# A change to a kernel

A Trainium2 kernel in raw Bass. Each change is traced through the code before it is run; then its result is given, and at the end why.

## The inputs

From the reference program:

~~~python
D_MODEL = 1024
BATCH = 1
SEQ = 256
DEPTH = 1
EPS = 1e-6
ROPE_THETA = 500000.0
ROPE_FRACTION = 4
ROT_HEAD_DIM = 64
ROPE_DIM = ROT_HEAD_DIM // ROPE_FRACTION
Q_BLOCK = 128
MAX_POS_OFFSET = 2048
DA_HEADS = 4
DA_QK_DIM = 64
DA_V_DIM = 2 * DA_QK_DIM
DA_WIDTH = DA_HEADS * DA_V_DIM
DS_HEADS = 8
DS_KV_HEADS = 2
DS_HEAD_DIM = 64
DS_WIDTH = DS_HEADS * DS_HEAD_DIM
IDX_HEADS = 8
IDX_DIM = 64
TOPK_MAX = 256
MEM_TOKENS = 256
MEM_HEADS = 4
MEM_HEAD_DIM = 128
MEM_WIDTH = MEM_HEADS * MEM_HEAD_DIM
PEER_HEADS = 8
PEER_N_KEYS = 128
PEER_N_EXPERTS = PEER_N_KEYS * PEER_N_KEYS
PEER_QUERY_DIM = 128
PEER_HALF = PEER_QUERY_DIM // 2
PEER_TOPK = 16
PEER_CHUNK = 128
DA_Q_COLS = DA_HEADS * 2 * DA_QK_DIM
DA_K_COLS = DA_HEADS * 2 * DA_QK_DIM
DA_V_COLS = DA_WIDTH
DS_Q_COLS = DS_WIDTH
DS_K_COLS = DS_KV_HEADS * DS_HEAD_DIM
DS_V_COLS = DS_KV_HEADS * DS_HEAD_DIM
IX_Q_COLS = IDX_HEADS * IDX_DIM
IX_K_COLS = IDX_DIM
IX_W_COLS = IDX_HEADS
GATE_COLS = 2 * D_MODEL
def setup_inputs(seed=0):
    out = dict(first_inputs(seed))
    for name, value in second_inputs(seed + 1).items():
        if name != "x":
            out[name + "_2"] = value
    return out
def setup_inputs(seed=0):
    import zlib
    import numpy as np
    out = dict(_drawn_inputs(seed))
    spreads = {}
    factors = {'da_subln_g': 3.205,
     'gate_bias': 5.436,
     'norm_mem_g': 8.0,
     'mem_kv_norm_g': 6.952,
     'norm_ffn_g': 2.803,
     'ffn_conv_b_2': 8.0,
     'ple_gate_norm_2': 5.828,
     'rw_a0_2': 4.268,
     'rw_k_k_2': 3.586,
     'rw_k_a_2': 2.727,
     'rw_ln_w_2': 3.106,
     'rw_ln_b_2': 8.0,
     'mla_q_norm_2': 8.0,
     'mla_kv_norm_2': 4.988}
    for name, (base, spread) in spreads.items():
        noise = np.random.default_rng([zlib.crc32(name.encode()), seed]).standard_normal(out[name].shape)
        drawn = base * np.exp(spread * noise) if base else spread * noise
        out[name] = __import__('jax').numpy.asarray(drawn.astype(out[name].dtype))
    for name, factor in factors.items():
        out[name] = (out[name] * factor).astype(out[name].dtype)
    return out
~~~

## The kernel

This version passes the check below. Parts that the changes do not touch are left out, as marked.

~~~python
import math
from contextlib import ExitStack, contextmanager
import numpy as np
import concourse.bass as bass
from concourse import mybir
F32 = mybir.dt.float32
I32 = mybir.dt.int32
U32 = mybir.dt.uint32
F32R = mybir.dt.float32r
ALU = mybir.AluOpType
ACT = mybir.ActivationFunctionType
AX = mybir.AxisListType.X
P = 128
T = 256
TT = T // P
# ... lines 16 to 22 left out
RING = 4
# ... lines 24 to 31 left out
L = 64
# ... lines 33 to 37 left out
N_KEYS = 128
PH = 8
PK = 16
# ... lines 41 to 58 left out
CONST_AT = {c: i for i, c in enumerate(CONSTS)}
# ... lines 60 to 92 left out
class Counter:
    def __init__(self, sem):
        self.sem, self.base, self.total = sem, 0, 0
# ... lines 96 to 98 left out
    def at(self, n):
        return self.base + n
# ... lines 101 to 110 left out
        self.source, self.sem, self.value = source, sem, value
# ... lines 112 to 124 left out
        self.at, self.until, self.banks = None, None, ()
# ... lines 126 to 151 left out
        self.place, self.gate, self.conv, self.taps, self.bias = place, gate, conv, taps, bias
class Unit:
    def __init__(self, mode, at, place, chunks, tile, count, block, source):
        self.mode, self.at, self.place, self.chunks = mode, at, place, chunks
        self.tile, self.count, self.block, self.source = tile, count, block, source
        self.end = (block + chunks * count) // HALF
class Kernel:
# ... lines 159 to 163 left out
        self.hn = sb("hn", [P, DC, T])
# ... lines 165 to 169 left out
        self.side = sb("side", [P, 6 * P])
        self.by_row = sb("by_row", [P, 2 * TT])
        self.small = sb("small", [P, 512])
        self.bank = [ctx.enter_context(nc.psum_tensor(f"bank{i}", [P, 512], F32)) for i in range(8)]
# ... lines 174 to 176 left out
        self.used = ctx.enter_context(nc.semaphore("weights_used"))
# ... lines 178 to 186 left out
    def room(self, floats, chunks=0):
        self.rooms += 1
        with self.nc.sbuf_tensor(f"arena{self.rooms}", [P, floats], F32) as self.arena:
# ... lines 190 to 196 left out
    def pairs(self, chunks):
        self.rooms += 1
        shape = [P, chunks, T]
        with self.nc.sbuf_tensor(f"a_high{self.rooms}", shape, F32R) as self.a_high, \
                self.nc.sbuf_tensor(f"a_low{self.rooms}", shape, F32R) as self.a_low:
# ... lines 202 to 208 left out
    def chain(self, eng, name):
# ... lines 210 to 212 left out
        def link(ins):
            ins.then_inc(c.up(), 1)
            eng.wait_ge(c.sem, c.total)
        return link
    def param(self, name, chunk=0):
        at = PARAM_AT[name] + chunk
# ... lines 219 to 221 left out
    def at(self, first, chunks, width=T):
        return self.arena[:, first:first + chunks * width].rearrange("p (c t) -> p c t", c=chunks)
# ... lines 224 to 233 left out
    def send(self, sp, g, at, source, it=0, turn=0):
        if g >= RING:
            sp.wait_ge(self.low, it * (2 * turn) + 2 * (g - RING + 1))
# ... lines 237 to 264 left out
    def split_high(self, act, h, it=0, turn=0):
        g = h // 2
        act.wait_ge(self.landed[g % RING], it * (8 * turn // RING) + self.landings(g))
        if h >= SLOTS:
            act.wait_ge(self.used, it * turn + (h - SLOTS + 1))
        self.nc.scalar.activation(self.w_high[:, h % SLOTS, :], self.raw(h), ACT.Copy)\
            .then_inc(self.high, 1)
    def split_low(self, dve, h, it=0, turn=0):
        dve.wait_ge(self.high, it * turn + (h + 1))
# ... lines 274 to 282 left out
        at = slice((n % HALF) * P, (n % HALF + 1) * P)
# ... lines 284 to 288 left out
        at = slice((n % HALF) * P, (n % HALF + count) * P)
# ... lines 290 to 295 left out
    def products(self, jobs, gated=None, also=None, bring=None, after=None, whole=None, beside=None,
# ... lines 297 to 343 left out
        rows = sorted({normed(u) for u, unit in enumerate(units)
# ... lines 345 to 350 left out
        room, prior, latest = {}, {}, {}
# ... lines 352 to 399 left out
        for source, at, chunks, start, _ in sources:
            duties += [(max(start - AHEAD, s0) + c // HALF, 0, "input", (source, c, at + c))
                       for c in range(chunks)]
        for i, (_, start, u) in enumerate(norms):
# ... lines 404 to 436 left out
        with nc.Block(no_gpsimd_drain=True) as block:
            @block.sync
            def _(sp):
                if bring is not None:
                    sp.dma_start(bring[0], bring[1]).then_inc(self.fetched.up(16), 16)
                self.stream(sp, last)
                if also_landed is not None:
                    sp.wait_ge(also_landed[0], also_landed[1])
            @block.tensor
            def _(pe):
# ... lines 447 to 479 left out
                for u, unit in enumerate(units):
                    if u == first_row:
# ... lines 482 to 488 left out
                        if rows:
                            ins.then_inc(turned.up(), 1)
# ... lines 491 to 543 left out
            def _(act):
# ... lines 545 to 548 left out
                for _, _, kind, what in duties:
# ... lines 550 to 567 left out
                    elif kind == "gate":
                        nc.scalar.activation(gates[:, what, :], gates[:, what, :], ACT.Sigmoid,
                                             bias=self.param("gate_bias", what)).then_inc(opened.up(), 1)
# ... lines 571 to 606 left out
                    elif kind == "gated":
                        u, phase = what
                        if phase == 1:
# ... lines 610 to 612 left out
                            for i in range(2):
                                c = 2 * u + i
                                ins = nc.scalar.activation(
                                    gated.conv[:, u % 2, i, :], gated.gate[:, u % 2, i, :],
                                    ACT.Identity, scale=self.param(gated.taps[2], c),
                                    bias=self.param(gated.bias, c))
# ... lines 619 to 623 left out
                    elif kind == "unit" and owner(*what) == 0:
# ... lines 625 to 630 left out
                        scale = 1.0 if i is None else self.by_row[:, 2 * i + h:2 * i + h + 1]
                        nc.scalar.activation(half(u, h)[1], self.shaped(half(u, h)), ACT.Copy,
                                             scale=scale).then_inc(copied[0].up(), 1)
            @block.vector
            def _(dve):
# ... lines 636 to 638 left out
                for _, _, kind, what in duties:
# ... lines 640 to 720 left out
                    elif kind == "unit":
# ... lines 722 to 729 left out
                        if u == first_row and rows and h == 0:
                            dve.wait_ge(turned.sem, turned.at(1))
# ... lines 732 to 757 left out
    def gate_unit(self, dve, link, gated, u, phase, inverse, banks, end, scaled, tapped, convolved,
                  gelued, copied):
        nc = self.nc
        bank = [b[:, :].rearrange("p (c t) -> p c t", c=2) for b in banks]
        gate, conv = gated.gate[:, u % 2, :, :], gated.conv[:, u % 2, :, :]
        each = inverse.unsqueeze(1).broadcast_to([P, 2, T])
        if phase == 0:
            dve.wait_ge(self.used, end)
            nc.vector.tensor_tensor(gate, bank[0], each, ALU.mult).then_inc(scaled.up(), 1)
# ... lines 767 to 797 left out
            def _(act):
                for c in range(chunks):
                    if c >= 2:
                        act.wait_ge(sums.sem, sums.at(c - 1))
                    nc.scalar.activation(sq[:, c % 2, 0:tokens], source(c), ACT.Square)\
                        .then_inc(squares.up(), 1)
                act.wait_ge(mean.sem, mean.at(1))
                nc.scalar.activation(rs, rs, ACT.Sqrt).then_inc(root.up(), 1)
            @block.tensor
            def _(pe):
                for c in range(chunks):
                    pe.wait_ge(squares.sem, squares.at(c + 1))
                    nc.tensor.matmul(ps, self.const("ones"), sq[:, c % 2, 0:tokens], start=c == 0,
                                     stop=c == chunks - 1).then_inc(sums.up(), 1)
            @block.vector
            def _(dve):
                link = self.chain(dve, "dve")
                dve.wait_ge(sums.sem, sums.at(chunks))
                link(nc.vector.tensor_scalar(rs, ps, 1.0 / size, eps, ALU.mult, ALU.add))
                nc.vector.reciprocal(rs, rs).then_inc(mean.up(), 1)
                dve.wait_ge(root.sem, root.at(1))
                for c in range(chunks):
                    g = gain(c)
                    nc.vector.scalar_tensor_tensor(out=to(c), in0=source(c), scalar=g, in1=rs,
                                                   op0=ALU.mult, op1=ALU.mult)
    def load(self):
        loaded = self.counter("loaded")
        soon = 6
        with self.nc.Block(no_gpsimd_drain=True) as block:
            @block.sync
            def _(sp):
# ... lines 829 to 846 left out
                sp.wait_ge(loaded.sem, loaded.total)
    def rope_tables(self, b, at, lam=None):
# ... lines 849 to 855 left out
        turns = self.at(at + 4 * T, 2)
# ... lines 857 to 868 left out
            def _(sp):
                if lam is not None:
                    return
                sp.dma_start(raw, self.dram["positions"][:, b * T:(b + 1) * T])\
                    .then_inc(loaded.up(16), 16)
# ... lines 874 to 913 left out
            def _(pe):
                pe.wait_ge(got.sem, got.at(1))
                nc.tensor.matmul(self.bank[0][:, 0:T], self.consts[0:1, CONST_AT["ones"], :], row,
                                 start=True, stop=True).then_inc(spread.up(), 1)
                if lam is not None:
                    pe.wait_ge(dots.sem, dots.at(1))
                    nc.tensor.matmul(self.bank[1][:, 0:2], self.consts[0:1, CONST_AT["ones"], :],
                                     dot[:, 0:2], start=True, stop=True).then_inc(weights.up(), 1)
            @block.scalar
            def _(act):
                if lam is not None:
                    act.wait_ge(weights.sem, weights.at(1))
                    nc.scalar.activation(lam[:, 1:3], self.bank[1][:, 0:2], ACT.Exp)\
                        .then_inc(exps.up(), 1)
                act.wait_ge(angles.sem, angles.at(1))
                nc.scalar.activation(tables, tables, ACT.Sin)
    def rope(self, which, tiles):
        nc = self.nc
        turned, mixed, along = (self.counter(s) for s in ("turned", "mixed", "cosines_in"))
# ... lines 933 to 935 left out
        with nc.Block(no_gpsimd_drain=True) as block:
            @block.tensor
            def _(pe):
                for i, t in enumerate(tiles):
                    p = t.shape[0]
                    if i >= 8:
                        pe.wait_ge(mixed.sem, mixed.at(i - 7))
                    nc.tensor.matmul(self.bank[i % 8][0:p, 0:T], rot[0:p, 0:p], t, start=True,
                                     stop=True).then_inc(turned.up(), 1)
            @block.vector
            def _(dve):
                link = self.chain(dve, "dve")
                for i, t in enumerate(tiles):
                    p = t.shape[0]
                    dve.wait_ge(turned.sem, turned.at(i + 1))
                    part = scratch[0:p, i % 2, :]
                    nc.vector.tensor_tensor(part, self.bank[i % 8][0:p, 0:T], sin[0:p, :], ALU.mult)\
                        .then_inc(mixed.up(), 1)
                    dve.wait_ge(mixed.sem, mixed.at(i + 1))
                    dve.wait_ge(along.sem, along.at(i + 1))
                    link(nc.vector.tensor_tensor(t, t, part, ALU.add))
            @block.gpsimd
            def _(pool):
                for i, t in enumerate(tiles):
                    pool.wait_ge(turned.sem, turned.at(i + 1))
                    nc.gpsimd.tensor_tensor(t, t, cos[0:t.shape[0], :], ALU.mult)\
                        .then_inc(along.up(), 1)
    def attention_steps(self, tag, groups, work, kept, stat, places, fill=None, lam=None):
        nc = self.nc
        scored, scaled, expd, turned, held, mixed, normed, faced, done = (
# ... lines 966 to 977 left out
        apart = 1 if lam is not None else 2
        count = n + 7
        def scores(f):
            return self.bank[score_at[f % ahead]][:, 0:flat[f][2]]
        def turns(f):
            return self.bank[turn_at[f % deep]][:, 0:flat[f][2]]
        def pe_steps(pe):
            def score(f):
# ... lines 986 to 988 left out
                nc.tensor.matmul(scores(f), q, k, start=True, stop=True).then_inc(scored.up(), 1)
            def turn(f):
                pe.wait_ge(expd.sem, expd.at(f + 1))
                if f >= deep:
                    pe.wait_ge(held.sem, held.at(f - deep + 1))
                for j in range(flat[f][2] // P):
                    each = slice(j * P, (j + 1) * P)
                    ins = nc.tensor.transpose(turns(f)[:, each], sc[f % 4][:, each],
                                              self.const("ident"))
                ins.then_inc(turned.up(), 1)
            def mix(f):
                _, _, keys, _, _, values, bank, col = flat[f]
                pe.wait_ge(held.sem, held.at(f + 1))
                if f in starts and starts.index(f) >= apart:
                    pe.wait_ge(normed.sem, normed.at(starts.index(f) - apart + 1))
# ... lines 1004 to 1028 left out
        def dve_steps(dve):
            link = self.chain(dve, "dve")
            def scale(f):
                _, _, keys, factor, more, _, _, _ = flat[f]
                dve.wait_ge(scored.sem, scored.at(f + 1))
                if f >= 4:
                    dve.wait_ge(turned.sem, turned.at(f - 3))
# ... lines 1036 to 1038 left out
            def norm(g):
                units, _ = groups[g]
                heads = len(units) // 2 if lam is not None else len(units)
                each = slice(starts[g], ends[g])
# ... lines 1043 to 1047 left out
                if lam is None:
                    if g >= 2:
                        dve.wait_ge(faced.sem, faced.at(g - 1))
                    nc.vector.tensor_tensor(split(kept[g % 2]), split(self.bank[units[0][6]][:, :]),
                                            over(parts[:, each]), ALU.mult).then_inc(normed.up(), 1)
# ... lines 1053 to 1081 left out
        def act_steps(act):
            for i in range(count):
# ... lines 1084 to 1089 left out
                if 0 <= i - 2 < n:
                    f = i - 2
                    act.wait_ge(turned.sem, turned.at(f + 1))
                    if f >= 2:
                        act.wait_ge(mixed.sem, mixed.at(f - 1))
                    nc.scalar.activation(pt[f % 2][:, 0:flat[f][2]], turns(f), ACT.Copy)\
                        .then_inc(held.up(), 1)
# ... lines 1097 to 1103 left out
            def _(pe):
                for _ in steps.pe(pe):
                    pass
            @block.scalar
            def _(act):
                for _ in steps.act(act):
                    pass
            @block.vector
            def _(dve):
                for _ in steps.dve(dve):
                    pass
    def first_mixer(self):
        nc = self.nc
        x, hn = self.x, self.hn
# ... lines 1118 to 1123 left out
        at = 34 * T + TT * 6 * P
# ... lines 1125 to 1153 left out
                         self.attention_steps("ds", sparse, work, kept, stat, places))
        turned = Roped(lambda n, c: fm[:, n:n + c, :], 18, self.const("rot_1"), self.cos, self.sin,
                       self.at(68 * T, 8))
        beside.at, beside.banks = "gates", (0, 1)
# ... lines 1158 to 1172 left out
            def _(dve):
                nc.vector.tensor_tensor(mixed, mixed, both, ALU.add)
        self.products([("w_out", "fm", mixed, None)])
        self.memory(kmem, vm)
    def head_norm_steps(self, o, sq, size, to):
# ... lines 1178 to 1199 left out
        def dve_steps(dve):
            link = self.chain(dve, "dve")
            for i in range(5):
# ... lines 1203 to 1207 left out
                if i == 2:
                    dve.wait_ge(root.sem, root.at(1))
                    for b in range(TT):
                        part = heads[:, 4 * b:4 * b + 4, :]
# ... lines 1212 to 1224 left out
    def choose_steps(self, qi, ki, tm, sel, idx, best, bank):
# ... lines 1226 to 1233 left out
        part = lambda f: idx[:, 2 + 2 * (f % 2):4 + 2 * (f % 2), 0:keys(f)]
        scores = lambda f: self.bank[bank][:, 0:2 * keys(f)].rearrange("p (h s) -> p h s", h=2)
        total = lambda b: idx[:, b, 0:(b + 1) * P]
# ... lines 1237 to 1248 left out
        def act_steps(act):
            for f in range(count):
                if f < 8:
# ... lines 1252 to 1254 left out
                    nc.scalar.activation(part(f), scores(f), ACT.Relu).then_inc(relued.up(), 1)
# ... lines 1256 to 1310 left out
    def peer(self):
        with self.room(N_KEYS * T):
            with self.pairs(DC):
                self.peer_scores()
            with self.nc.sbuf_tensor("hot", [P, 2, 4, 4, P], F32) as hot:
                self.expert_weights(hot)
            with self.nc.sbuf_tensor("s_high", [P, SIDES, T], F32R) as s_high, \
                    self.nc.sbuf_tensor("s_low", [P, SIDES, T], F32R) as s_low:
                self.expert_sum(s_high, s_low)
    def peer_scores(self):
        nc = self.nc
        x, hn = self.x, self.hn
# ... lines 1323 to 1327 left out
        self.products([("peer_q", "fm", Normed(x, "norm_ffn_g"), lambda n, c: q[:, n:n + c, :])],
                      bring=(keys, self.dram["sub_keys"]), whole=hn)
        with nc.Block(no_gpsimd_drain=True) as block:
            @block.tensor
            def _(pe):
                pe.wait_ge(self.fetched.sem, self.fetched.total)
                for t in range(TT):
                    for c in range(2):
                        for h in range(PH):
                            r = 64 * c
                            ins = nc.tensor.matmul(
                                self.bank[4 * t + 2 * c + h // 4][:, (h % 4) * P:(h % 4 + 1) * P],
                                q[r:r + 64, h, t * P:(t + 1) * P], keys[r:r + 64, h, :],
                                start=True, stop=True)
                            if h % 4 == 3:
                                ins.then_inc(scored.up(), 1)
            @block.scalar
            def _(act):
                for b in range(8):
                    act.wait_ge(scored.sem, scored.at(b + 1))
                    nc.scalar.activation(sc[:, 4 * b:4 * b + 4, :],
                                         self.bank[b][:, :].rearrange("p (h k) -> p h k", h=4),
                                         ACT.Copy)
        self.expert_scores(sc, scratch + 32 * N_KEYS)
    def expert_scores(self, sc, at):
        nc = self.nc
        hn = self.hn
# ... lines 1355 to 1359 left out
        turns = N_KEYS // RING
# ... lines 1361 to 1364 left out
        with nc.Block(no_gpsimd_drain=True) as block:
            @block.sync
            def _(sp):
                with sp.Fori(0, turns - 2) as it:
                    for k in range(RING):
                        g = start + k
                        self.send(sp, g, g % RING, u[it * RING + (g - PEER_AT)], it, RING)
                self.sent += (turns - 2) * RING
                self.stream(sp, first + 2 * N_KEYS + AHEAD)
            @block.tensor
            def _(pe):
                def turn(it):
# ... lines 1377 to 1393 left out
                turn(0)
                with pe.Fori(1, turns) as it:
                    turn(it)
            @block.scalar
            def _(act):
                def turn(it):
                    for k in range(RING):
                        for i in range(2):
                            self.split_high(act, first + AHEAD + 2 * k + i, it, halves)
                        act.wait_ge(self.used, it * halves + (first + 2 * k + 2))
                        to = self.arena[:, bass.ds(it * (RING * T) + k * T, T)]
                        nc.scalar.activation(to, self.bank[k % 4][:, 0:T], ACT.Gelu)\
                            .then_inc(gelued.sem, 1)
                for c in range(DC):
                    nc.scalar.activation(self.a_high[:, c, :], hn[:, c, :], ACT.Copy)\
                        .then_inc(cut[0].up(), 1)
                with act.Fori(0, free_from) as it:
                    turn(it)
                act.wait_ge(chosen.sem, chosen.at(1))
                with act.Fori(free_from, turns) as it:
                    turn(it)
            @block.vector
            def _(dve):
                for c in range(DC):
                    dve.wait_ge(cut[0].sem, cut[0].at(c + 1))
                    nc.vector.tensor_tensor(self.a_low[:, c, :], hn[:, c, :],
                                            self.a_high[:, c, :].bitcast(F32), ALU.subtract)\
# ... lines 1421 to 1426 left out
                with dve.Fori(whole, turns) as it:
                    for h in range(halves):
                        self.split_low(dve, first + AHEAD + h, it, halves)
        gelued.total += N_KEYS
        self.split += 2 * N_KEYS
        self.taken += N_KEYS * BLK
    def choose_experts(self, dve, sc, at, chosen):
# ... lines 1434 to 1440 left out
        side = self.side.rearrange("p (n t s) -> p n t s", n=3, t=TT)
# ... lines 1442 to 1445 left out
        def best(four, every):
# ... lines 1447 to 1451 left out
            for rest in (0, 8):
                part = slice(rest, rest + 8)
                for values, scores, _ in four:
                    ins = nc.vector.max(out=scores[:, part], in_=values)
                    if scores is four[-1][1]:
                        link(ins)
                    count()
                for values, scores, places in four:
                    ins = nc.vector.max_index(out=places[:, part], in_max=scores[:, part],
                                              in_values=values)
                    if scores is four[-1][1]:
                        link(ins)
                    count()
                for values, scores, _ in four if not rest else []:
                    ins = nc.vector.match_replace(out=values, in_to_replace=scores[:, part],
                                                  in_values=values, imm_value=TAKEN)
                    if scores is four[-1][1]:
# ... lines 1469 to 1474 left out
        iota = self.consts[:, CONST_AT["iota"], 0:PK]
        for t in range(TT):
            for h in range(PH):
                a, b = top[:, 16 * t + h, :], top[:, 16 * t + 8 + h, :]
                link(nc.vector.tensor_tensor(
                    pair[:, h, :].rearrange("p (a b) -> p a b", a=PK),
                    a.unsqueeze(2).broadcast_to([P, PK, PK]),
                    b.unsqueeze(1).broadcast_to([P, PK, PK]), ALU.add))
# ... lines 1483 to 1485 left out
            for h in range(0, PH, 4):
                best([(pair[:, i, :], side[:, 2, t, i * PK:(i + 1) * PK],
# ... lines 1488 to 1492 left out
            for n in range(2):
                rank = spot[:, 1 + n, :]
                link(nc.vector.tensor_copy(rank, rank.bitcast(U32)))
                link(nc.vector.tensor_tensor(
                    hit, rank.unsqueeze(2).broadcast_to([P, PH * PK, PK]),
                    iota.unsqueeze(1).broadcast_to([P, PH * PK, PK]), ALU.is_equal))
# ... lines 1499 to 1501 left out
                numbers = where[:, 16 * t + 8 * n:16 * t + 8 * n + 8, :]
                hit4 = hit.rearrange("p (h k) r -> p h k r", h=PH)
                link(nc.vector.tensor_tensor(hit4, hit4, numbers.unsqueeze(2)
                                             .broadcast_to([P, PH, PK, PK]), ALU.mult))
# ... lines 1506 to 1508 left out
                link(nc.vector.tensor_reduce(side[:, n, t, :], hit, AX, ALU.add))
                low()
                low()
                low()
        nc.vector.tensor_copy(spot[:, 0, 0:1], spot[:, 0, 0:1]).then_inc(chosen.up(), 1)
        return made[0]
    def expert_weights(self, hot):
        nc = self.nc
        side = self.side.rearrange("p (n t s) -> p n t s", n=3, t=TT)
        turned = self.hn[:, 0:3, :]
        g = side[:, 2, :, :].rearrange("p t (h k) -> p (t h) k", k=PK)
        total = self.small[:, 0:16]
        shifted, expd, weighed, spun = (self.counter(s) for s in
                                        ("shifted", "expd", "weighted", "probs_turned"))
        with nc.Block(no_gpsimd_drain=True) as block:
            @block.vector
            def _(dve):
                link = self.chain(dve, "dve")
                link(nc.vector.tensor_copy(total.unsqueeze(2), g[:, :, 0:1]))
                nc.vector.tensor_tensor(g, g, total.unsqueeze(2).broadcast_to([P, TT * PH, PK]),
                                        ALU.subtract).then_inc(shifted.up(), 1)
                dve.wait_ge(expd.sem, expd.at(1))
                link(nc.vector.tensor_reduce(total, g, AX, ALU.add))
                link(nc.vector.reciprocal(total, total))
                nc.vector.tensor_tensor(g, g, total.unsqueeze(2).broadcast_to([P, TT * PH, PK]),
                                        ALU.mult).then_inc(weighed.up(), 1)
                dve.wait_ge(spun.sem, spun.at(1))
                for n in range(3):
                    nc.vector.tensor_copy(turned[:, n, :],
                                          self.bank[n // 2][:, (n % 2) * T:(n % 2 + 1) * T])
            @block.scalar
            def _(act):
                act.wait_ge(shifted.sem, shifted.at(1))
                nc.scalar.activation(g, g, ACT.Exp).then_inc(expd.up(), 1)
            @block.tensor
            def _(pe):
                pe.wait_ge(weighed.sem, weighed.at(1))
                for n in range(3):
                    for t in range(TT):
                        ins = nc.tensor.transpose(
# ... lines 1549 to 1593 stand in the diff
                    if later(it):
                        dve.wait_ge(crossed.sem, it * step + crossed.at(b - step + 1))
                    for i in range(batch):
                        t = it * each + (b * batch + i)
                        one = lambda n: turned[:, n, bass.ds(t, 1)]
                        ins = nc.vector.tensor_scalar(hot[:, 1, b, i, :], iota, one(1), one(2),
                                                      ALU.is_equal, ALU.mult)
# ... lines 1601 to 1626 stand in the diff
                                               stop=True)
                    ins.then_inc(crossed.sem, 1)
                for b in range(step):
                    cross(0, b)
# ... lines 1631 to 1637 stand in the diff
        first = 2 * (PEER_AT + N_KEYS)
        halves = 2 * RING
        turns = N_KEYS // RING
        v = self.dram["peer_v"]
        assert self.split == first + AHEAD
        start = self.sent
        assert start == PEER_AT + N_KEYS + AHEAD // 2 + RING
        cut = self.counter("input_high"), self.counter("input_low")
        with nc.Block(no_gpsimd_drain=True) as block:
            @block.sync
            def _(sp):
                with sp.Fori(0, turns - 2) as it:
                    for k in range(RING):
                        g = start + k
                        self.send(sp, g, g % RING, v[it * RING + (g - PEER_AT - N_KEYS)], it, RING)
                self.sent += (turns - 2) * RING
                self.stream(sp, first + 2 * N_KEYS + AHEAD)
            @block.tensor
            def _(pe):
                def turn(it):
                    for k in range(RING):
                        pe.wait_ge(cut[1].sem, it * RING + cut[1].at(k + 1))
                        for i in range(2):
                            h = first + 2 * k + i
                            pe.wait_ge(self.low, it * halves + (h + 1))
                            for n in range(HALF):
                                c = HALF * i + n
                                s = slice(n * P, (n + 1) * P)
                                to = self.bank[c // 2][:, (c % 2) * T:(c % 2 + 1) * T]
                                opens = isinstance(it, int) and k == 0 and c % 2 == 0
                                ins = self.three(to, ((self.w_high[:, h % SLOTS, s],
                                                       self.w_low[:, h % SLOTS, s]),
                                                      (s_high[:, k % SIDES, :], s_low[:, k % SIDES, :])),
                                                 opens, False, skip_group_check=True)
                            ins.then_inc(self.used, 1)
                turn(0)
                with pe.Fori(1, turns) as it:
                    turn(it)
            @block.scalar
            def _(act):
                def side(k, it):
                    act.wait_ge(self.used, it * halves + (first + 2 * (k - SIDES + 1)))
                    nc.scalar.activation(s_high[:, k % SIDES, :],
                                         self.arena[:, bass.ds(it * (RING * T) + k * T, T)],
                                         ACT.Copy).then_inc(cut[0].sem, 1)
                def turn(it, last=False):
                    for k in range(RING):
                        for i in range(2):
                            self.split_high(act, first + AHEAD + 2 * k + i, it, halves)
                        if not last or k < RING - 2:
                            side(k + 2, it)
                side(0, 0)
                side(1, 0)
                with act.Fori(0, turns - 1) as it:
                    turn(it)
                turn(turns - 1, True)
            @block.vector
            def _(dve):
                def side(k, it):
                    dve.wait_ge(cut[0].sem, it * RING + cut[0].at(k + 1))
                    nc.vector.tensor_tensor(s_low[:, k % SIDES, :],
                                            self.arena[:, bass.ds(it * (RING * T) + k * T, T)],
                                            s_high[:, k % SIDES, :].bitcast(F32), ALU.subtract)\
                        .then_inc(cut[1].sem, 1)
                def turn(it, last=False):
                    for k in range(RING):
                        for i in range(2):
                            self.split_low(dve, first + AHEAD + 2 * k + i, it, halves)
                        if not last or k < RING - 2:
                            side(k + 2, it)
                side(0, 0)
                side(1, 0)
                with dve.Fori(0, turns - 1) as it:
                    turn(it)
                turn(turns - 1, True)
                dve.wait_ge(self.used, first + 2 * N_KEYS)
                for b in range(DC // 2):
                    part = self.x[:, 2 * b:2 * b + 2, :]
                    nc.vector.tensor_tensor(part, part, self.bank[b][:, :].rearrange(
                        "p (c t) -> p c t", c=2), ALU.add)
        for c in cut:
            c.total += N_KEYS
        self.split += 2 * N_KEYS
        self.taken += N_KEYS * BLK
    def ffn(self, l):
        nc = self.nc
        x, hn = self.x, self.hn
# ... lines 1725 to 1732 left out
    def ple(self, l):
        nc = self.nc
        x, hn = self.x, self.hn
        p, e, gate = self.at(PLE_AT, 2), self.at(PLE_AT + 2 * T, 8), self.at(PLE_AT + 10 * T, 8)
        self.products([(f"ple_proj.{l}", "fm", p, lambda n, c: e[:, n:n + c, :]),
                       (f"ple_gate.{l}", "fm", Normed(x, f"ple_gate_norm_2.{l}"),
                        Applied(lambda n, c: gate[:, n:n + c, :], e, f"ple_norm_2.{l}", x))],
                      also=Normed(e, f"ple_norm_2.{l}"), after=(self.fetched, self.fetched.total))
    def mla(self):
        nc = self.nc
        x, hn = self.x, self.hn
# ... lines 1744 to 1757 left out
            def _(dve):
                for h in range(16):
                    nc.vector.tensor_copy(k[64:96, h, :], down[64:96, 5, :])
# ... lines 1761 to 1763 left out
        for b in range(TT):
            n = (b + 1) * P
            for half in range(2):
                groups.append(([(q[0:96, h, b * P:n], k[0:96, h, 0:n], n, 96 ** -0.5, masks[b],
# ... lines 1768 to 1772 left out
    def hybrid(self):
        nc = self.nc
        x, hn = self.x, self.hn
# ... lines 1776 to 1783 left out
        at, bt, kt, ends = place(4), place(4), place(4), place(16, 4)
# ... lines 1785 to 1792 left out
        mixing.at, mixing.until, mixing.banks = "hyb_fm", "lora", (0, 1, 2, 3, 4, 5)
# ... lines 1794 to 1809 left out
        slots += [self.at(8 * T, 16, P),
                  hn[:, :, :].rearrange("p c (m t) -> p (c m) t", t=P)]
# ... lines 1812 to 1817 left out
    def mixing_steps(self, rw, mixed, keep, bent):
# ... lines 1819 to 1826 left out
        def act_steps(act):
            for i in range(count):
                if i == 0:
                    act.wait_ge(ready.sem, ready.at(1))
                if i < len(order):
                    c = order[i]
                    nc.scalar.activation(mixed[:, c, :], rw[:, c, :], ACT.Copy,
                                         scale=keep[:, c:c + 1]).then_inc(faded.up(), 1)
# ... lines 1835 to 1855 left out
    def branches(self, q, k, v, out, work, mixed, lora, bonus, rt, at, bt, kt, ends, v_tm, spare):
# ... lines 1857 to 1874 left out
        with nc.Block(no_gpsimd_drain=True) as block:
            @block.tensor
            def _(pe):
# ... lines 1878 to 1915 left out
                for t in range(TT):
# ... lines 1917 to 1919 left out
                    ins.then_inc(turned.up(), 1)
# ... lines 1921 to 1937 left out
            def _(act):
                for c in range(4):
                    nc.scalar.activation(sw[:, c, :], sw[:, c, :], ACT.Sigmoid,
                                         bias=self.param("rw_w0_2", c)).then_inc(opened.up(), 1)
                for c in range(4):
                    nc.scalar.activation(a[:, c, :], a[:, c, :], ACT.Sigmoid,
                                         bias=self.param("rw_a0_2", c)).then_inc(opened.up(), 1)
                for h in range(H):
                    act.wait_ge(scored.sem, scored.at(h + 1))
                    bank = self.bank[h % 4][:, 0:W]
                    nc.scalar.activation(z_(h), bank, ACT.Copy, scale=64 ** -0.5).then_inc(zs.up(), 1)
                    nc.scalar.activation(l_(h), bank, ACT.Abs, scale=64 ** -0.5).then_inc(soft.up(), 1)
                    if h == 3:
                        act.wait_ge(turned.sem, turned.at(1))
# ... lines 1952 to 1955 left out
                for h in range(H):
                    act.wait_ge(soft.sem, soft.at(h + 1))
                    nc.scalar.activation(l_(h), l_(h), ACT.Exp, scale=-1.0).then_inc(eased.up(), 1)
# ... lines 1959 to 1962 left out
                nc.scalar.activation(at, at, ACT.Exp, scale=-C).then_inc(decays.up(), 1)
                for h in range(H):
                    act.wait_ge(eased.sem, eased.at(h + 1))
                    nc.scalar.activation(l_(h), l_(h), ACT.Ln, bias=1.0).then_inc(logged.up(), 1)
# ... lines 1967 to 1970 left out
            def _(dve):
# ... lines 1972 to 2006 left out
                nc.vector.tensor_tensor(at, cum, sw, ALU.subtract).then_inc(decay.up(), 1)
                dve.wait_ge(turned.sem, turned.at(2))
# ... lines 2009 to 2061 left out
    def over_heads(self, pe, values, bank):
        for c in range(4):
            for t in range(TT):
                each = values[:, t, c * P:(c + 1) * P]
# ... lines 2066 to 2077 left out
    def chunk_matrices(self, at, bt, kt, rt, tm, W, qb, qk, tnv, ta, slots, bonus):
        nc = self.nc
        A, B, C, A2, B2 = slots
        at_tm, _, _, v_tm = tm
# ... lines 2082 to 2092 left out
        def inner(b, *sides):
            each = slice(b // 2 * P, (b // 2 + 1) * P)
# ... lines 2095 to 2173 left out
        made, kept, turned, stood = (self.counter(s) for s in ("matrices_made", "matrices_kept",
                                                             "turned", "turned_kept"))
        turns = {2: [(0, 0), (0, 1), (1, 0), (1, 1)], 4: [(2, 0), (2, 1)]}
        sources = at, bt, kt
        with nc.Block(no_gpsimd_drain=True) as block:
            @block.tensor
            def _(pe):
                for n, (make, _) in enumerate(steps):
# ... lines 2182 to 2192 left out
                    for j, (i, t) in enumerate(turns.get(n, [])):
# ... lines 2194 to 2198 left out
                        ins.then_inc(turned.up(), 1)
            @block.scalar
            def _(act):
                for c in range(4):
                    nc.scalar.activation(bonus[:, c, :], bonus[:, c, :], ACT.Identity,
                                         bias=self.param("rw_ln_b_2", c))
                for n, (j, (i, t)) in enumerate((j, which) for some in turns.values()
                                                for j, which in enumerate(some)):
                    act.wait_ge(turned.sem, turned.at(n + 1))
                    nc.scalar.activation(tm[i][:, t, :], self.bank[2 * j + 1][:, :], ACT.Copy)\
                        .then_inc(stood.up(), 1)
            @block.vector
            def _(dve):
                self.dve_wait = dve.wait_ge
                for n, (_, take) in enumerate(steps):
                    for b in range(4):
                        dve.wait_ge(made.sem, made.at(4 * n + b + 1))
                        take(b).then_inc(kept.up(), 1)
    def recur(self, ta, rt, tnv, tm, qb, qk, ends, y, state, u):
        nc = self.nc
        _, b_tm, k_tm, v_tm = tm
# ... lines 2220 to 2226 left out
        with nc.Block(no_gpsimd_drain=True) as block:
            @block.tensor
            def _(pe):
                for n in range(T // L):
                    t, base = n // 2, 64 * (n % 2)
                    now, rows = slice(L * n, L * n + L), slice(base, base + 64)
# ... lines 2233 to 2271 left out
            def _(act):
                for n in range(T // L):
                    act.wait_ge(read.sem, read.at(n + 1))
                    for p in range(2):
                        nc.scalar.activation(y[64 * p:64 * p + 64, :, L * n:L * n + L],
                                             quarter(2 + p, 64 * p), ACT.Copy).then_inc(y1.up(), 1)
            @block.vector
            def _(dve):
                link = self.chain(dve, "dve")
                nc.vector.memset(state, 0.0).then_inc(moved.up(), 1)
                for n in range(T // L):
                    t, base = n // 2, 64 * (n % 2)
                    rows = slice(base, base + 64)
# ... lines 2285 to 2303 left out
                    for p in range(2):
                        part = y[64 * p:64 * p + 64, :, L * n:L * n + L]
# ... lines 2306 to 2315 left out
            def _(pe):
                self.head_sums(pe, y, 0).then_inc(summed.up(), 1)
                pe.wait_ge(centred.sem, centred.at(1))
                self.token_sums(pe, sq, 2).then_inc(sized.up(), 1)
                pe.wait_ge(rooted.sem, rooted.at(1))
                self.over_heads(pe, by_token, 3).then_inc(spread.up(), 1)
            @block.scalar
            def _(act):
                act.wait_ge(shrunk.sem, shrunk.at(1))
                self.wide_root(size, by_head).then_inc(rooted.up(), 1)
# ... lines 2326 to 2347 left out
    def finish(self):
        nc = self.nc
        x, hn = self.x, self.hn
# ... lines 2351 to 2353 left out
        inverse, total = self.small[:, 0:T], self.bank[7][:, 0:T]
        with nc.Block(no_gpsimd_drain=True) as block:
            @block.scalar
            def _(act):
# ... lines 2358 to 2362 left out
                for c in range(DC):
# ... lines 2364 to 2366 left out
                    nc.scalar.activation(x[:, c, :], x[:, c, :], ACT.Copy,
                                         scale=self.param("final_norm_2", c)).then_inc(gained.up(), 1)
            @block.tensor
            def _(pe):
                for c in range(DC):
                    pe.wait_ge(squares.sem, squares.at(c // 2 + 1))
                    ins = nc.tensor.matmul(total, self.const("ones"), hn[:, c, :], start=c == 0,
                                           stop=c == DC - 1)
                ins.then_inc(sums.up(), 1)
            @block.vector
            def _(dve):
                link = self.chain(dve, "dve")
                dve.wait_ge(sums.sem, sums.at(1))
                link(nc.vector.tensor_scalar(inverse, total, 1.0 / D, EPS, ALU.mult, ALU.add))
                nc.vector.reciprocal(inverse, inverse).then_inc(mean.up(), 1)
                dve.wait_ge(root.sem, root.at(1))
                for c in range(0, DC, 2):
                    dve.wait_ge(gained.sem, gained.at(c + 2))
                    nc.vector.tensor_tensor(x[:, c:c + 2, :], x[:, c:c + 2, :], inverse.unsqueeze(1)
                                            .broadcast_to([P, 2, T]), ALU.mult).then_inc(ready.up(), 1)
            @block.sync
            def _(sp):
                for c in range(0, DC, 2):
                    sp.wait_ge(ready.sem, ready.at(c // 2 + 1))
                    sp.dma_start(self.out[:, c:c + 2, :], x[:, c:c + 2, :]).then_inc(stored.up(16), 16)
                sp.wait_ge(stored.sem, stored.at(16 * DC // 2))
# ... lines 2393 to 2518 left out
~~~

## The check

Each version is built for the chip and then run in the instruction-level simulator with its race detector on. The run must end, and the outputs must be finite and agree with the reference within bounds. A version can fail by a data race, a semaphore race, a deadlock, NaN or inf, wrong values, a read of memory that it has not written, or a refusal by the build. The simulator fills memory that was never written with NaN and refuses most reads of bytes that still belong to an earlier tile.

## Change 1, to the kernel above

~~~diff
--- before.py
+++ after.py
@@ -1549,45 +1549,70 @@
                             self.bank[n // 2][:, (n % 2) * T + t * P:(n % 2) * T + (t + 1) * P],
                             side[:, n, t, :], self.const("ident"))
                 ins.then_inc(spun.up(), 1)
-        apart, left, right, crossed, merged = (
+        apart, left, right, crossed, merged, merged_pool, far, held = (
             self.counter(s) for s in ("numbers_apart", "left_made", "right_made", "rows_crossed",
-                                     "merged"))
+                                     "merged", "merged_pool", "numbers_positive", "rows_held"))
         scores = self.arena[:, 0:N_KEYS * T].rearrange("p (j t) -> p j t", t=T)
         iota = self.const("iota")
         step, batch = 4, 4
         each = step * batch
         turns = T // each
         later = lambda it: not isinstance(it, int) or it > 0
-        distance = self.hn[:, 4:8, :].rearrange("p (b c) (t k) -> p b (c t) k", b=2, k=N_KEYS)
+        own = step - 1
+        spare = self.hn[:, 4:8, :].rearrange("p (b c) (t k) -> p b (c t) k", b=2, k=N_KEYS)
+        distance = [spare[:, 0, :, :], spare[:, 1, :, :],
+                    self.small[:, :].rearrange("p (t k) -> p t k", k=N_KEYS)]
+        distance.append(distance[0])
+        aside = self.side[:, 0:batch * N_KEYS]
+        def merge_on(eng, it, b, rows):
+            part = scores[:, :, bass.ds(it * each + b * batch, batch)]
+            return eng.tensor_tensor(part, part, rows.rearrange("p (t j) -> p j t", t=batch), ALU.mult)
         with nc.Block(no_gpsimd_drain=True) as block:
             @block.scalar
             def _(act):
-                def subtract(it, b):
-                    if later(it) or b >= 2:
-                        act.wait_ge(left.sem, it * step + left.at(b - 1))
-                    for i in range(batch):
-                        number = turned[:, 0, bass.ds(it * each + (b * batch + i), 1)]
-                        ins = nc.scalar.activation(distance[:, b % 2, i, :], iota, ACT.Abs,
-                                                   scale=-1.0, bias=number)
-                    ins.then_inc(apart.sem, 1)
-                def make(it, b):
-                    act.wait_ge(apart.sem, it * step + apart.at(b + 1))
+                def hold(it):
+                    act.wait_ge(crossed.sem, it * step + crossed.at(step))
                     if later(it):
-                        act.wait_ge(crossed.sem, it * step + crossed.at(b - step + 1))
-                    nc.scalar.activation(hot[:, 0, b, :, :], distance[:, b % 2, :, :], ACT.Relu,
-                                         scale=-1.0, bias=1.0).then_inc(left.sem, 1)
+                        act.wait_ge(merged_pool.sem, it + merged_pool.at(0))
+                    nc.scalar.activation(aside, self.bank[own][:, :], ACT.Copy).then_inc(held.sem, 1)
                 def turn(it):
                     for b in range(step):
-                        subtract(it, b + 1)
-                        make(it, b)
-                subtract(0, 0)
+                        if b == 2 and later(it):
+                            hold(it - 1)
+                        act.wait_ge(apart.sem, it * step + apart.at(b + 1))
+                        nc.scalar.activation(distance[b], distance[b], ACT.Abs).then_inc(far.sem, 1)
+                        act.wait_ge(far.sem, it * step + far.at(b + 1))
+                        if later(it):
+                            act.wait_ge(crossed.sem, it * step + crossed.at(b - step + 1))
+                        nc.scalar.activation(hot[:, 0, b, :, :], distance[b], ACT.Relu,
+                                             scale=-1.0, bias=1.0).then_inc(left.sem, 1)
                 turn(0)
-                with act.Fori(1, turns - 1) as it:
+                with act.Fori(1, turns) as it:
                     turn(it)
+                hold(turns - 1)
+            @block.gpsimd
+            def _(pool):
+                def subtract(it, b):
+                    if later(it) and b < own:
+                        pool.wait_ge(left.sem, it * step + left.at((b or step) - step + (b > 0)))
+                    elif b == own:
+                        pool.wait_ge(left.sem, it * step + left.at(1))
+                    numbers = turned[:, 0, bass.ds(it * each + b * batch, batch)]
+                    nc.gpsimd.tensor_tensor(distance[b],
+                                            iota.unsqueeze(1).broadcast_to([P, batch, N_KEYS]),
+                                            numbers.unsqueeze(2).broadcast_to([P, batch, N_KEYS]),
+                                            ALU.subtract).then_inc(apart.sem, 1)
+                def merge(it):
+                    pool.wait_ge(held.sem, it + held.at(1))
+                    merge_on(nc.gpsimd, it, own, aside).then_inc(merged_pool.sem, 1)
                 for b in range(step):
-                    if b < step - 1:
-                        subtract(turns - 1, b + 1)
-                    make(turns - 1, b)
+                    subtract(0, b)
+                with pool.Fori(1, turns) as it:
+                    for b in range(step):
+                        subtract(it, b)
+                        if b == 2:
+                            merge(it - 1)
+                merge(turns - 1)
             @block.vector
             def _(dve):
                 def make(it, b):
@@ -1601,26 +1626,28 @@
                     ins.then_inc(right.sem, 1)
                 def merge(it, b):
                     dve.wait_ge(crossed.sem, it * step + crossed.at(b + 1))
-                    part = scores[:, :, bass.ds(it * each + b * batch, batch)]
-                    nc.vector.tensor_tensor(part, part, self.bank[b % step][:, :].rearrange(
-                        "p (t j) -> p j t", t=batch), ALU.mult).then_inc(merged.sem, 1)
-                for b in range(step):
-                    make(0, b)
-                    if b >= 2:
-                        merge(0, b - 2)
-                with dve.Fori(1, turns) as it:
+                    merge_on(nc.vector, it, b, self.bank[b][:, :]).then_inc(merged.sem, 1)
+                def turn(it):
                     for b in range(step):
                         make(it, b)
-                        merge(it, b - 2)
-                for b in range(2):
-                    merge(turns - 1, step - 2 + b)
+                        if b >= 2:
+                            merge(it, b - 2)
+                        elif b == 0 and later(it):
+                            merge(it - 1, 2)
+                turn(0)
+                with dve.Fori(1, turns) as it:
+                    turn(it)
+                merge(turns - 1, 2)
+                dve.wait_ge(merged_pool.sem, merged_pool.at(turns))
             @block.tensor
             def _(pe):
                 def cross(it, b):
                     pe.wait_ge(left.sem, it * step + left.at(b + 1))
                     pe.wait_ge(right.sem, it * step + right.at(b + 1))
-                    if later(it):
-                        pe.wait_ge(merged.sem, it * step + merged.at(b - step + 1))
+                    if later(it) and b < own:
+                        pe.wait_ge(merged.sem, it * own + merged.at(b - own + 1))
+                    elif later(it):
+                        pe.wait_ge(held.sem, it + held.at(0))
                     for i in range(batch):
                         ins = nc.tensor.matmul(self.bank[b][:, i * P:(i + 1) * P],
                                                hot[:, 0, b, i, :], hot[:, 1, b, i, :], start=True,
@@ -1631,7 +1658,10 @@
                 with pe.Fori(1, turns) as it:
                     for b in range(step):
                         cross(it, b)
-        for s in (apart, left, right, crossed, merged):
+        merged.total += own * turns
+        merged_pool.total += turns
+        held.total += turns
+        for s in (apart, left, far, right, crossed):
             s.total += T // batch
     def expert_sum(self, s_high, s_low):
         nc = self.nc
~~~

### Trace

1. The hunks in order.
 - Counters: adds `merged_pool`, `far` and `held`.
 - Buffers: `distance` becomes a list: two halves of `hn[:, 4:8]`, `small`, then the first half again. `aside` is `side[:, 0:512]`. `merge_on` is new.
 - Scalar: loses its subtraction; gains an in-place Abs and `hold`, a copy of bank 3 into `aside`.
 - GpSimd (new): subtracts, and merges row 3 of each turn into `scores`.
 - Vector: merges only b = 0, 1, 2, then waits on `merged_pool`.
 - Tensor: `cross` waits on `merged` for b < 3 and on `held` for b = 3.
 - Totals: `merged` 3*16, `merged_pool` and `held` 16, the rest 64.

2. Shapes. `hn[:, 4:8, :]` is [P,4,256]; with b=2 and k=128 it gives c=2, t=2, so each half is [P,4,128]. `small` is 512 floats, giving [P,4,128]. `side` is 768 floats, and `aside` takes 512. `turned` is `hn[:, 0:3]`, so `spare` does not overlap it. No allocation grows.

3. Operand legality. The GpSimd subtraction reads `iota`, `turned` and writes `distance`, all SBUF. Its merge reads `aside` and `scores`, also SBUF. The Trainium skill's PSUM page states that GpSimd cannot touch PSUM; bank 3 is instead read by Scalar in `nc.scalar.activation(aside, self.bank[own][:, :], ACT.Copy)`, which is allowed. Each Q7 core works on its own 16 partitions, and no operand here crosses partitions, so the stale-read hazard between cores does not arise.

4. Does GpSimd overwrite a distance still in use? Relu (it,b) raises `left` to 4it+b+1.
 - b=0 waits 4it + (4-4+0) = 4it, which is Relu (it-1,3), the last reader of the shared half.
 - b=1 waits 4it-2, Relu (it-1,1).
 - b=2 waits 4it-1, Relu (it-1,2).
 - b=3 waits 4it+1, Relu (it,0), also in turn 0, since the `elif b == own` does not ask `later`.
 - Numbers: it=1 gives 4, 2, 3, 5; it=15 gives 60, 58, 59, 61. Each count names exactly the last reader.

5. Scalar chain. Abs (it,b) waits `apart` 4it+b+1, Relu waits `far` 4it+b+1 raised by that Abs. So write, in-place rewrite and read are each semaphore-ordered. Relu writes `hot[:, 0, b]` after `crossed` 4it+b-3, which is cross (it-1,b). The value is relu(1-|iota-number|), the same one-hot; only the sign inside the absolute value turns.

6. Bank reuse. For b < 3, merge (it-1,b) is number 3(it-1)+b+1 = 3it+b-2 in `merged`. The wait is `it * own + merged.at(b - own + 1)` = 3it+b-2. At it=1 that is 1, 2, 3. The Vector order is merges 0, 1 in a turn and 2 early in the next, so the numbering 0,1,2 holds. For b=3, `hold(it-1)` raises `held` to it, and the wait is `it + held.at(0)`. Bank 3 therefore has no Tensor write beside the Scalar read.

7. `aside`. `hold(k)` waits `crossed` 4k+4 and, for k > 0, `merged_pool` k, which counts merges 0..k-1. From the loop, `hold(it - 1)` gets an expression, so `later` is true and the it=1 wait is for base+0: trivially met and harmless. GpSimd `merge(k)` waits `held` k+1. The old contents of `side` were read by the transposes and Vector work of the block before.

8. Is there a cycle? In turn 0 GpSimd issues b=0..2, then waits `left` 1; Scalar can make it from `apart` 1 and `far` 1.
 - Turn 1: GpSimd subtracts 0, 1, 2 needing left 4, 2, 3, all from Scalar's turn 0, which needs `apart` 4 and no hold. GpSimd's `merge(0)` then waits `held` 1.
 - Scalar reaches `hold(0)` after b=0,1 of turn 1, needing `apart` 6, already issued, and `crossed` 1 and 2.
 - `hold(0)` needs `crossed` 4: cross (0,3) needs left 4 and right 4. Vector gives right 4 after merge (0,0), which needs only `crossed` 1.
 - Scalar's b=2 needs `apart` 7, issued before `merge(0)`; b=3 needs `apart` 8, issued after it. No cycle.
 - Middle turn 7: cross (7,2) needs `merged` 21, from merge (6,2), which Vector issues right after make (7,0); that make needs cross (6,0) only. Cross (7,3) needs `held` 7, from `hold(6)` ahead of Relu (7,2). Order is consistent.
 - End: `hold(15)` waits `crossed` 64 and `merged_pool` 15; merge 14 ran in GpSimd's turn 15. Then `merge(15)` waits `held` 16, and Vector's final wait of 16 is met.

9. Do Vector and GpSimd race in `scores`? Vector takes columns 16it+0..11 and GpSimd 16it+12..15 of each 256-wide row. They interleave but share no element, and the in-place multiply touches each column once. A detector that joined bounding ranges would complain, though the same addresses are never accessed; exact patterns leave nothing unordered.

10. Block exit. `no_gpsimd_drain=True` could leave GpSimd's last merge pending when `expert_sum` reads the arena. `dve.wait_ge(merged_pool.sem, merged_pool.at(turns))` closes it: merge 15 has completed by then, and GpSimd runs nothing after it.

11. Block entry. `subtract(0, 0)` has no wait, yet reads `turned` written by Vector in the block before, and `subtract(0, 2)` writes `small`, previously Vector's `total`. Their order rests on the boundary between blocks covering GpSimd. The option's name drops a drain of GpSimd's own work, not its join; the block's code is not printed. The previous block printed no GpSimd work that would need draining.

12. Semaphore discipline. `apart` and `merged_pool` rise on GpSimd only, `far`, `left` and `held` on Scalar, `right` and `merged` on Vector, `crossed` on Tensor. Totals are 64 for the five per-batch counters, 48, 16 and 16. They equal the increments counted above. The tuple of eight names matches the eight strings in order. The `counter` body is left out.

13. Weighing. No fault follows from the printed lines. The riskiest new access is GpSimd's in-place merge into the arena beside Vector, closed by disjoint columns and by Vector's last wait on `merged_pool`; the unguarded first subtraction rests on the block boundary. A pass is forecast.

Verdict before the run: it passes the check (chance of passing: 83 in 100).

### Result

The version passed the check. It also gave the right result on a Trainium2 chip.

## Why change 1 passed

A near version failed with a data race:

~~~text
RaceCondition: Single-core race (core 0)
READ(arena3) without proper synchronization with prior op WRITE(arena3) which is Pool instruction #85, but this READ is only synchronized with Pool instructions through #84.
Prior Instruction I-6311 :  PL TensorTensor wait:S[rows_held]>=16 out=[dt.float32@arena3_set+252:[[32768, 128], [256, 128], [1, 4]]] in=[dt.float32@arena3_set+252:[[32768, 128], [256, 128], [1, 4]], dt.float32@side_set:[[768, 128], [1, 128], [128, 4]]] op=AluOpType.mult  update:S[merged_pool]++1
[cut]
~~~

From that version to this one:

~~~diff
--- before.py
+++ after.py
@@ -1639,4 +1639,5 @@
                     turn(it)
                 merge(turns - 1, 2)
+                dve.wait_ge(merged_pool.sem, merged_pool.at(turns))
             @block.tensor
             def _(pe):
~~~

The easiest place to break was the end of the block. `merge(turns - 1)` on GpSimd multiplies the last four token columns into `scores` in place, and `expert_sum` then reads that arena. In this block no other printed engine waits for that last merge: `hold(turns - 1)` waits only for `merged_pool` 15. The line that closes it is `dve.wait_ge(merged_pool.sem, merged_pool.at(turns))`, a wait for 16.

The near version differs by that line alone. Its message names the Pool multiply with `wait:S[rows_held]>=16`, writing at offset 252 = 16*15 + 12, so it is merge 15. It says the READ of `arena3` is "only synchronized with Pool instructions through #84", one short. The reader is not named; likely it is the Scalar copy from `self.arena` in `expert_sum`'s `side(0, 0)`, whose columns 0 to 255 include 252 to 255.

The rule comes from the message: here the end of a `no_gpsimd_drain=True` block did not order Pool's last write before the next block's read. The skill agrees in kind: put a wait on the producer's completion semaphore between the two. The near version on a chip: not run.

The trace in hindsight. The forecast was right. Step 10 decided it: it quoted the added wait and gave the undrained last merge as its reason, which the near run confirms.



The recounts hold: `left` waits 60, 58, 59, 61 in the last turn; `merged` 21 for cross (7,2); 48, 16 and 16 for the new totals; columns 16it+12 to 16it+15 for GpSimd, which the message's offset 252 matches.

Step 11 rested on unprinted block code and on reading the option's name. The pass settles that entry for the simulator, as it settles step 9's doubt about a bounding-range detector. Step 13 named the interleaved merge the riskiest access, but credited the final wait too.

To carry over. When work that writes a shared buffer moves to GpSimd inside a block that skips its drain, check that another engine in the block waits for GpSimd's last completion count before a later block reads that buffer.
